# A change to a kernel

A Trainium2 kernel in raw Bass. Each change is traced through the code before it is run; then its result is given, and at the end why.

## The inputs

From the reference program:

~~~python
D_MODEL = 1024
BATCH = 1
SEQ = 512
DEPTH = 2
N_META = 16
BLOCK = 128
HEAD_DIM = 64
RWKV_WIDTH = D_MODEL // 2
FOX_WIDTH = D_MODEL - RWKV_WIDTH
RWKV_HEADS = RWKV_WIDTH // HEAD_DIM
FOX_HEADS = FOX_WIDTH // HEAD_DIM
D_FF = 2816
LORA_DECAY = 64
LORA_A = 64
LORA_V = 32
LORA_G = 160
NORM_EPS = 1e-6
LNX_EPS = 64e-5
NEG_INF = -1e30
N_RWKV_COLS = 3 * RWKV_WIDTH + LORA_DECAY + LORA_A + LORA_G
N_FOX_COLS = 3 * FOX_WIDTH + FOX_HEADS
N_COLS = N_RWKV_COLS + N_FOX_COLS
kernel_name = 'hybrid_rwkv7_fox_macaron_trunk'
_drawn_inputs = setup_inputs
def setup_inputs(seed: int = 0) -> dict:
    key = jax.random.key(seed)
    ks = jax.random.split(key, 24)
    f32 = jnp.float32
    def nrm(k, shape, scale):
        return jax.random.normal(k, shape, f32) * scale
    def unif(k, shape, lo, hi):
        return jax.random.uniform(k, shape, f32, lo, hi)
    dm1 = DEPTH - 1
    return {
        'x': nrm(ks[0], (BATCH, SEQ, D_MODEL), 1.0),
        'meta_tokens': nrm(ks[1], (N_META, D_MODEL), 1.0),
        'norm_gains': 1.0 + nrm(ks[2], (DEPTH, 6, D_MODEL), 0.02),
        'ffn_w_in': nrm(ks[3], (DEPTH, 2, D_MODEL, 2 * D_FF), D_MODEL ** -0.5),
        'ffn_w_out': nrm(ks[4], (DEPTH, 2, D_FF, D_MODEL), D_FF ** -0.5),
        'w_in': nrm(ks[5], (DEPTH, D_MODEL, N_COLS), D_MODEL ** -0.5),
        'w_in_vres': nrm(ks[6], (dm1, D_MODEL, LORA_V), D_MODEL ** -0.5),
        'shift_mu': unif(ks[7], (DEPTH, N_RWKV_COLS), 0.0, 1.0),
        'shift_mu_vres': unif(ks[8], (dm1, LORA_V), 0.0, 1.0),
        'decay_up': nrm(ks[9], (DEPTH, LORA_DECAY, RWKV_WIDTH), 0.1),
        'decay_bias': unif(ks[10], (DEPTH, RWKV_WIDTH), -6.0, -1.0),
        'iclr_up': nrm(ks[11], (DEPTH, LORA_A, RWKV_WIDTH), 0.5 * LORA_A ** -0.5),
        'iclr_bias': nrm(ks[12], (DEPTH, RWKV_WIDTH), 0.1),
        'gate_up': nrm(ks[13], (DEPTH, LORA_G, RWKV_WIDTH), LORA_G ** -0.5),
        'vres_up': nrm(ks[14], (dm1, LORA_V, RWKV_WIDTH), 0.5 * LORA_V ** -0.5),
        'vres_bias': 1.0 + nrm(ks[15], (dm1, RWKV_WIDTH), 0.1),
        'k_k': 0.85 + nrm(ks[16], (DEPTH, RWKV_WIDTH), 0.02),
        'k_a': 1.0 + nrm(ks[17], (DEPTH, RWKV_WIDTH), 0.02),
        'r_k': nrm(ks[18], (DEPTH, RWKV_HEADS, HEAD_DIM), 0.1),
        'ln_x_w': 1.0 + nrm(ks[19], (DEPTH, RWKV_WIDTH), 0.02),
        'ln_x_b': nrm(ks[20], (DEPTH, RWKV_WIDTH), 0.02),
        'forget_bias': unif(ks[21], (DEPTH, FOX_HEADS), 1.0, 6.0),
        'fox_out_gain': 1.0 + nrm(ks[22], (DEPTH, FOX_WIDTH), 0.02),
        'w_out': nrm(ks[23], (DEPTH, D_MODEL, D_MODEL), D_MODEL ** -0.5),
    }
def setup_inputs(seed=0):
    import zlib
    import numpy as np
    out = dict(_drawn_inputs(seed))
    spreads = {}
    factors = {'shift_mu_vres': 29.776,
     'iclr_bias': 3.054,
     'vres_bias': 142.48,
     'k_k': 29.22,
     'k_a': 5.579,
     'ln_x_w': 27.061,
     'ln_x_b': 59.755,
     'fox_out_gain': 12.986,
     'w_in_vres': 8.0,
     'vres_up': 8.0}
    for name, (base, spread) in spreads.items():
        noise = np.random.default_rng([zlib.crc32(name.encode()), seed]).standard_normal(out[name].shape)
        drawn = base * np.exp(spread * noise) if base else spread * noise
        out[name] = __import__('jax').numpy.asarray(drawn.astype(out[name].dtype))
    for name, factor in factors.items():
        out[name] = (out[name] * factor).astype(out[name].dtype)
    return out
~~~

## The kernel

This version passes the check below. Parts that the changes do not touch are left out, as marked.

~~~python
from contextlib import ExitStack
import numpy as np
import concourse.bass as bass
from concourse import mybir
D_MODEL = 1024
SEQ = 512
N_META = 16
DEPTH = 2
D_FF = 2816
HEAD = 64
WIDTH = 512
P = 128
T = SEQ + N_META
HT = T // 2
DT = D_MODEL // P
WT = WIDTH // P
# ... lines 17 to 20 left out
LAST = T - (N_CHUNK - 1) * CHUNK
QT = [0, 107, 214, 321, 428, 528]
NQ = len(QT) - 1
HEADS = WIDTH // HEAD
NORM_EPS = 1e-6
# ... lines 26 to 31 stand in the diff
FFN_UNITS = 2 * (FH + DT)
PROJ_UNITS = 14
WO_UNITS = DT // 2
LAYER_UNITS = 2 * FFN_UNITS + PROJ_UNITS + WO_UNITS
QF, KF, VF, R, K, V, WA, GD, MISC = 0, 4, 8, 12, 16, 20, 24, 25, 26
N_TILES = 27
FORGET_ROW = 64
GAIN, MU = 0, 6 * DT
DBIAS = MU + N_TILES - R
IBIAS, VBIAS, KKG, KAG, RKG, LNW, LNB, FOXG = (DBIAS + WT * n for n in range(1, 9))
FBIAS = FOXG + WT
N_PAR = FBIAS + 1
LEVELS = 6
IDENT, ONES, HEADSUM, CAUSAL, PAIRMASK = 0, 128, 256, 384, 512
LEVEL = PAIRMASK + 256
RESET = LEVEL + LEVELS * P
N_CONST = RESET + T
# ... lines 49 to 53 left out
def build(nc, h_in, ffn_in, ffn_out, proj, w_out, lora, params, consts, out):
    ctx = ExitStack()
    with ctx:
        def sb(name, shape, dt=F32):
            return ctx.enter_context(nc.sbuf_tensor(name, shape, dt))
        def sem(name):
            return ctx.enter_context(nc.semaphore(name))
        h = sb("h", [P, DT, T])
        raw = sb("raw", [P, 2, UNIT])
        v_first = sb("v_first", [P, WT, T])
        cst = sb("cst", [P, N_CONST])
        prm = sb("prm", [P, DEPTH * N_PAR])
        root = sb("root", [P, T])
        rs_pre = sb("rs_pre", [P, T])
        rs_post = sb("rs_post", [P, T])
# ... lines 69 to 73 left out
        with ExitStack() as low:
            def lo_sb(name, shape, dt=F32):
                return low.enter_context(nc.sbuf_tensor(name, shape, dt))
# ... lines 77 to 80 left out
            c_tok = lo_sb("c_tok", [P, NQ, HEADS])
# ... lines 82 to 93 left out
        with ExitStack() as f:
            def ff_sb(name, shape, dt=F32):
                return f.enter_context(nc.sbuf_tensor(name, shape, dt))
# ... lines 97 to 104 left out
        aa = sb("aa", [P, WT, T])
        ll = sb("ll", [P, WT, T])
        kk = sb("kk", [P, WT, T])
        bonus = sb("bonus", [P, WT, T])
        ps = ctx.enter_context(nc.psum_tensor("ps", [P, 8, 512], F32))
        def spread(ap, n):
            return ap.unsqueeze(1).broadcast_to([ap.shape[0], n, ap.shape[1]])
        def tile(i, n=1):
            return tiles[:, i * T:(i + n) * T]
        def group(i, c0=0, c1=T, p0=0, p1=P):
            return tiles[p0:p1, i * T:(i + WT) * T].rearrange("p (m t) -> p m t", m=WT)[:, :, c0:c1]
# ... lines 116 to 128 stand in the diff
        e_fwd = [e_all[:, q, 0:WT * (CHUNK + 1)].rearrange("p (m t) -> p m t", m=WT) for q in range(2)]
        e_bwd = [e_all[:, q, WT * (CHUNK + 1):].rearrange("p (m t) -> p m t", m=WT) for q in range(2)]
        shifted = [ll[:, 0:3, :].rearrange("p m t -> p (m t)")[:, q * 532:q * 532 + T + 1] for q in range(2)]
        delta = [kk[:, q, :] for q in range(2)]
        def par(l, col, p0=0, p1=P):
            return prm[p0:p1, l * N_PAR + col:l * N_PAR + col + 1]
        ident = cst[:, IDENT:IDENT + P]
        ones = cst[:, ONES:ONES + P]
        headsum = cst[:, HEADSUM:HEADSUM + P]
        ident4 = spread(ident, WT)
        def pair(b):
            return ps[:, b:b + 2, 0:HT]
        def halves(ap):
            return ap.rearrange("p (a t) -> p a t", a=2)
# ... lines 143 to 150 left out
        w_split = sem("w_split")
        unit_done = sem("unit_done")
        evacuated = sem("evacuated")
# ... lines 154 to 170 left out
        tiles_ready = sem("tiles_ready")
        dve_step = sem("dve_step")
        act_step = sem("act_step")
        shift_zero = sem("shift_zero")
        fg_exp = sem("fg_exp")
        fg_abs = sem("fg_abs")
        c_ready = sem("c_ready")
        c_turned = sem("c_turned")
        c_tok_ready = sem("c_tok_ready")
# ... lines 180 to 195 left out
        lora_in = sem("lora_in")
        ksq_ready = sem("ksq_ready")
        decay_done = sem("decay_done")
        iclr_done = sem("iclr_done")
        vres_done = sem("vres_done")
        knorm_done = sem("knorm_done")
        decay_sig = sem("decay_sig")
# ... lines 203 to 209 stand in the diff
        bd_zero = sem("bd_zero")
        e_ready = sem("e_ready")
        ar_built = sem("ar_built")
        bkv_built = sem("bkv_built")
# ... lines 214 to 248 left out
        v_mixed = sem("v_mixed")
# ... lines 250 to 254 left out
        def unit_base(l, phase):
            return l * LAYER_UNITS + {"a": 0, "proj": FFN_UNITS, "wo": FFN_UNITS + PROJ_UNITS,
                                      "b": FFN_UNITS + PROJ_UNITS + WO_UNITS}[phase]
# ... lines 258 to 315 left out
        def _(pe):
# ... lines 317 to 347 left out
            def start_unit(u, base):
                pe.wait_ge(w_split, u + (base + 1))
                wait(pe, evacuated, u + (base - 1))
            def both(bank, w, x, first=True, last=True):
                for half in range(2):
                    ins = product(ps[:, bank + half, 0:HT], w, x[:, half * HT:(half + 1) * HT], first, last)
                return ins
            def statistics(l, n, units_before):
                s = 6 * l + n
                wait(pe, evacuated, units_before)
# ... lines 358 to 360 left out
                both(norm_bank(l, n), ones, sqb[:, (DT - 1) % 2, :], False, True).then_inc(stat_done, 1)
# ... lines 362 to 387 left out
            def projection(l):
                base = unit_base(l, "proj")
                def unit(k, i):
# ... lines 391 to 396 left out
                        statistics(l, 2, base)
                    for m, ins in enumerate(products):
                        if k == 1 and m == 0:
                            pe.wait_ge(root_ready, 6 * l + 3)
# ... lines 401 to 407 stand in the diff
                    ins = pe.transpose(ps[0:n, 4 + j // 4, (j % 4) * P:(j % 4 + 1) * P], c_all[:, QT[j]:QT[j + 1]], ident)
                ins.then_inc(c_turned, 1)
                pe.wait_ge(c_tok_ready, l + 1)
            def attend(l, pr, n_piece):
                pairs = pr + l * WT
                step = pairs * (2 * NQ)
                def scores(s):
                    j, a = divmod(s, 2)
                    nk = QT[j + 1]
# ... lines 417 to 420 left out
                    else:
                        pe.wait_ge(score_read, step + (s if wide else s - 1))
# ... lines 423 to 426 left out
                def turn(s):
                    j, a = divmod(s, 2)
                    n = QT[j + 1] - QT[j]
                    pe.wait_ge(diag_ready, step + (s + 1))
                    if s == 0:
                        pe.wait_ge(vz_ready, pairs + 1)
                    else:
                        pe.wait_ge(prob_t_ready, step + s)
# ... lines 435 to 438 left out
                def values(s):
                    j, a = divmod(s, 2)
                    n = QT[j + 1] - QT[j]
                    pe.wait_ge(prob_t_ready, step + (s + 1))
                    if a == 0 and j:
                        pe.wait_ge(att_read, pairs * NQ + j)
# ... lines 445 to 450 left out
                if n_piece in (1, 3):
# ... lines 452 to 455 left out
                    both(4, ones, c_one[:, a, :]).then_inc(c_spread, 1)
                elif n_piece == 2:
                    pe.wait_ge(v_copied, pairs + 1)
                    for j in range(NQ):
                        n = QT[j + 1] - QT[j]
                        ins = pe.transpose(ps[0:n, 6 + j // 4, (j % 4) * P:(j % 4 + 1) * P], v_pair[:, QT[j]:QT[j + 1]], ident)
# ... lines 462 to 464 left out
                elif n_piece > 4:
                    s, kind = step_piece(n_piece)
                    if kind == 0 and s + 1 < 2 * NQ:
                        scores(s + 1)
                    elif kind == 1:
                        turn(s)
# ... lines 471 to 476 stand in the diff
                    n = WT * l + m
                    todo = [(WA, decay_done, decay_sig, n), (WA, iclr_done, iclr_sig, n), (MISC, vres_done, vres_sig, n - WT)]
                    for i, (src, done, read, count) in enumerate(todo[:3 if l else 2]):
                        if m:
                            pe.wait_ge(read, count)
                        both(2 * i, lora_w[:, i * WIDTH + m * P:i * WIDTH + (m + 1) * P], tile(src)).then_inc(done, 1)
                    pe.wait_ge(ksq_ready, n + 1)
# ... lines 484 to 496 stand in the diff
                if l:
                    pe.wait_ge(vres_sig, WT * l)
                pe.wait_ge(bd_zero, 2 * (l + 1))
                def chunk(c, b, n, beside):
# ... lines 501 to 504 left out
                    for pr in range(WT):
                        if pr >= 2:
                            pe.wait_ge(gram_ready, cc * WT + (pr - 1))
                        for i in range(2):
                            ins = product(ps[:, pr % 2, i * 256:(i + 1) * 256], bkv[:, b, pr, i * P:(i + 1) * P], ar[:, b, pr, :])
# ... lines 510 to 573 left out
            def head_outputs(l):
# ... lines 575 to 586 left out
                def variance(m):
# ... lines 588 to 590 left out
                    both(2 * (m % 2), headsum, aa[:, m, :]).then_inc(var_done, 1)
                def gate(m):
# ... lines 593 to 596 left out
                    both(b, gate_w[:, WIDTH + m * P:WIDTH + (m + 1) * P], tile(MISC), False, True).then_inc(g_done, 1)
# ... lines 598 to 634 left out
                units(pe, WO_UNITS, unit)
                statistics(l, 3, base + WO_UNITS - 1)
                pe.wait_ge(root_ready, 6 * l + 4)
            pe.wait_ge(cst_loaded, 16)
# ... lines 639 to 645 stand in the diff
                mixer_out(l)
                ffn(l, "b", 2 * l + 1, 4 * l + 3, 4)
        @block.scalar
        def _(act):
            eps_pre, eps_half, eps_lnx, one = (eps[:, n:n + 1] for n in range(4))
            def copy(dst, src):
                return act.activation(dst, src, ACT.Copy)
            def split_hi(cols, base, k, i=0):
# ... lines 654 to 656 left out
                copy(w_hi[:, slot(base, k), 0:cols], raw[:, slot(base, k), 0:cols]).then_inc(hi_ready, 1)
            def square(s, k, i, ap):
                if k == 0:
                    wait(act, stat_done, s)
                    act.activation(acc[:, :], ap, ACT.Square).then_inc(sq_ready, 1)
                else:
                    wait(act, acc_added, i * 2 + ((DT - 2) * s + max(k - 2, 0)))
                    act.activation(sqb[:, k % 2, :], ap, ACT.Square).then_inc(sq_ready, 1)
            def load_ln(n):
                act.activation(warm[:, n:n + 1], one, ACT.Ln)
            def inverse_root(l, n, scale, bias):
                count = 6 * l + n + 1
                act.wait_ge(stat_done, count)
                act.activation(halves(root[:, :]), pair(norm_bank(l, n)), ACT.Ln, bias=bias, scale=scale).then_inc(root_ready, 1)
                act.wait_ge(root_ready, count)
                act.activation((rs_pre, rs_post)[n % 2][:, :], root[:, :], ACT.Exp, scale=-0.5).then_inc(rs_ready, 1)
            def prepare(l, g, n, units_before):
                wait(act, unit_done, units_before)
                for m in range(DT):
# ... lines 676 to 679 left out
                    act.activation(x_hi[:, m, :], h[:, m, :], ACT.Copy, scale=par(l, GAIN + n * DT + m)).then_inc(x_hi_ready, 1)
                    square(6 * l + n, m, 0, h[:, m, :])
            def ffn(l, which, f, n):
                for fh in range(2):
                    base = unit_base(l, which) + fh * (FH + DT)
                    def unit_in(k, i):
# ... lines 686 to 695 left out
                        copy(hid_hi[:, u, :], hid[:, q, :]).then_inc(hid_hi_ready, 1)
                    def unit_out(k, i):
# ... lines 698 to 702 left out
                        if fh == 1:
                            act.wait_ge(evacuated, u + (base + FH + 1))
# ... lines 705 to 712 left out
            def projection(l):
                base = unit_base(l, "proj")
                def unit(k, i):
                    if 0 < k < PROJ_UNITS - 1:
                        split_hi(UNIT // 2 if k == PROJ_UNITS - 2 else UNIT, base, k + 1, i)
# ... lines 718 to 735 stand in the diff
                def exponent(s):
                    j, a = divmod(s, 2)
                    n = QT[j + 1] - QT[j]
                    act.wait_ge(max_ready, step + (s + 1))
                    if s >= 2:
                        act.wait_ge(prob_turned, step + (s - 1))
                    act.activation(prob[0:n, a, 0:QT[j + 1]], score[0:n, a, 0:QT[j + 1]], ACT.Exp,
                                   bias=neg_max[0:n, a:a + 1], accum_out=row_sum[0:n, a:a + 1]).then_inc(prob_ready, 1)
                def by_key(s):
                    j, a = divmod(s, 2)
                    n = QT[j + 1] - QT[j]
                    act.wait_ge(prob_turned, step + (s + 1))
                    if j:
                        act.wait_ge(att_done, pairs * NQ + j)
# ... lines 750 to 754 left out
                if n_piece == 0:
                    for a in range(2):
                        rows = slice(a * HEAD, (a + 1) * HEAD)
                        act.activation(qz[rows, a, :], tiles[rows, bass.ds((pr + QF) * T, T)], ACT.Copy, scale=HEAD ** -0.5).then_inc(q_ready, 1)
                    copy(v_pair[:, :], tiles[:, bass.ds((pr + VF) * T, T)]).then_inc(v_copied, 1)
                elif n_piece in (1, 3):
                    act.wait_ge(c_spread, pairs * 2 + (n_piece // 2 + 1))
                    copy(halves(c_key[:, n_piece // 2, :]), pair(4)).then_inc(c_key_ready, 1)
                elif n_piece == 2:
                    act.wait_ge(v_turned, pairs + 1)
                    for a in range(2):
                        cols = slice(a * HEAD, (a + 1) * HEAD)
                        copy(vz[0:QT[1], a, 0:4, cols], ps[0:QT[1], 6, :].rearrange("p (j c) -> p j c", j=4)[:, :, cols])
                        ins = copy(vz[0:T - QT[4], a, 4, cols], ps[0:T - QT[4], 7, cols])
# ... lines 769 to 771 left out
                else:
                    s, kind = step_piece(n_piece)
                    if kind == 0 and s + 1 < 2 * NQ:
                        exponent(s + 1)
                    elif kind == 1:
# ... lines 777 to 802 stand in the diff
                act.wait_ge(att_zero, l + 1)
                def prepare_chunk(c, b, n):
                    tokens = bass.ds(c * CHUNK, n)
                    act.activation(e_fwd[b][:, :, 1:n + 1], ll[:, :, tokens], ACT.Exp, scale=-DECAY)
                    act.activation(e_bwd[b][:, :, 0:n], ll[:, :, tokens], ACT.Exp, scale=DECAY).then_inc(e_ready, 1)
                    for a in range(2):
                        ins = copy(bkv[a * HEAD:(a + 1) * HEAD, b, :, 2 * P + a * HEAD:2 * P + a * HEAD + n],
                                   group(V, p0=a * HEAD, p1=(a + 1) * HEAD)[:, :, tokens])
                    ins.then_inc(v_built, 1)
                def copy4(dst, bank):
                    return copy(dst, ps[:, bank, :].rearrange("p (m c) -> p m c", m=WT))
                def chunk(c, b, n, following, beside):
                    cc = c + l * N_CHUNK
                    for pr in range(WT):
                        act.wait_ge(turned, cc * WT + (pr + 1))
                        copy(tok[:, pr, :], ps[:, 2 + pr % 2, 0:3 * P]).then_inc(tok_ready, 1)
# ... lines 819 to 840 left out
                def pair_of_chunks(pr, last):
# ... lines 842 to 844 left out
                    act.wait_ge(att_done, (pr + l * WT) * NQ + NQ)
# ... lines 846 to 848 left out
            def head_outputs(l):
                g, n = 4 * l + 2, WT * l
                def inv_root(dst, bank, bias, read):
                    act.activation(halves(dst), pair(bank), ACT.Ln, bias=bias, scale=1.0 / HEAD).then_inc(read, 1)
                act.wait_ge(mean_done, n + 1)
                for m in range(WT):
                    act.activation(ll[:, m, :], tile(QF + m), ACT.Square).then_inc(fsq_ready, 1)
                for m in range(WT):
                    act.wait_ge(oc_ready, n + m + 1)
                    act.activation(aa[:, m, :], tile(R + m), ACT.Square).then_inc(osq_ready, 1)
# ... lines 859 to 861 left out
                for m in range(WT):
                    act.activation(ll[:, m, :], ll[:, m, :], ACT.Exp, scale=-0.5).then_inc(frs_ready, 1)
                for m in range(WT):
# ... lines 865 to 867 left out
                    act.activation(aa[:, m, :], aa[:, m, :], ACT.Exp, scale=-0.5).then_inc(ors_ready, 1)
# ... lines 869 to 871 left out
            def operands(m, g, n):
                act.wait_ge(f_ready, n + m + 1)
                copy(x_hi[:, m + WT, :], tile(QF + m)).then_inc(x_hi_ready, 1)
                act.wait_ge(o_ready, n + m + 1)
                copy(x_hi[:, m, :], tile(R + m)).then_inc(x_hi_ready, 1)
            def mixer_out(l):
                base = unit_base(l, "wo")
                def unit(k, i):
# ... lines 880 to 883 left out
                    act.wait_ge(evacuated, i * 2 + (base + k + 1))
# ... lines 885 to 893 left out
            act.dma_start(cst[:, :], consts).then_inc(cst_loaded, 16)
            act.wait_ge(small_loaded, 16)
            act.wait_ge(eps_set, 4)
            split_hi(UNIT, 0, 0)
            split_hi(UNIT, 0, 1)
            for l in range(DEPTH):
                prepare(l, 0, 0, unit_base(l, "a"))
# ... lines 901 to 907 stand in the diff
                split_hi(UNIT, unit_base(l, "wo"), 0)
                head_outputs(l)
                mixer_out(l)
                prepare(l, 3, 4, unit_base(l, "b"))
                ffn(l, "b", 2 * l + 1, 4)
        @block.vector
        def _(dve):
            links = [0]
            def link(ins):
# ... lines 917 to 922 stand in the diff
                dve.tensor_tensor(w_lo[:, q, 0:cols], raw[:, q, 0:cols], w_hi[:, q, 0:cols], ALU.subtract).then_inc(w_split, 1)
            def x_lo_of(l, g, n, m):
                dve.wait_ge(x_hi_ready, DT * (4 * l + g) + m + 1)
                dve.scalar_tensor_tensor(x_lo[:, m, :], h[:, m, :], par(l, GAIN + n * DT + m), x_hi[:, m, :],
                                         ALU.mult, ALU.subtract).then_inc(x_lo_ready, 1)
            def update(l, post, y, following):
                by_pool, own = len(POOL_TILES) * (3 * l + post), (DT - len(POOL_TILES)) * (3 * l + post)
                dve.wait_ge(rs_ready, 6 * l + 2 * post + 2)
                def scale(m):
                    dve.tensor_tensor(y[:, m, :], y[:, m, :], rs_post[:, :], ALU.mult).then_inc(y_scaled_dve, 1)
                todo = [m for m in range(DT) if m not in POOL_TILES]
                scale(todo[0])
                for m in range(DT):
# ... lines 936 to 943 left out
                    dve.scalar_tensor_tensor(h[:, m, :], y[:, m, :], par(l, GAIN + (2 * post + 1) * DT + m), h[:, m, :],
                                             ALU.mult, ALU.add).then_inc(h_ready, 1)
# ... lines 946 to 948 left out
            def ffn(l, which, f, n):
                for fh in range(2):
                    base = unit_base(l, which) + fh * (FH + DT)
                    def unit_in(k, i):
# ... lines 953 to 961 left out
                        dve.tensor_tensor(halves(gs[:, q, :]), pair(4 * q), halves(rs_pre[:, :]), ALU.mult).then_inc(gs_ready, 1)
                        dve.wait_ge(unit_done, u + (base + 1))
                        dve.tensor_tensor(halves(us[:, q, :]), pair(4 * q + 2), halves(rs_pre[:, :]), ALU.mult).then_inc(evacuated, 1)
                        dve.wait_ge(hid_hi_ready, e)
                        dve.tensor_tensor(hid_lo[:, u, :], hid[:, q, :], hid_hi[:, u, :], ALU.subtract).then_inc(hid_lo_ready, 1)
                    def unit_out(k, i):
# ... lines 968 to 973 left out
                        if fh == 0:
                            dve.tensor_copy(halves(y_ffn[:, u, :]), pair(4 * q)).then_inc(evacuated, 1)
                        else:
                            dve.tensor_tensor(halves(y_ffn[:, u, :]), pair(4 * q), halves(y_ffn[:, u, :]), ALU.add).then_inc(evacuated, 1)
# ... lines 978 to 981 left out
            def projection(l):
# ... lines 983 to 986 left out
                def heads_unit(k, i):
# ... lines 988 to 994 left out
                    ins.then_inc(evacuated, 1)
                def shifted_unit(k, i):
# ... lines 997 to 1000 left out
                    wait(dve, tiles_ready, i * 4 + (15 * l + 2 * k - R))
                    for j in range(1 if single else 2):
                        ins = dve.tensor_tensor(halves(shifted[j][:, 1:T + 1]), pair(4 * slot(base, k) + 2 * j), halves(rs_pre[:, :]), ALU.mult)
                    ins.then_inc(evacuated, 1)
                    for j in range(1 if single else 2):
                        number = 2 * k + j - R
                        dve.wait_ge(delta_ready, i * 4 + (15 * l + number + 1))
                        if isinstance(i, int):
                            dst, mu = tile(R + number), par(l, MU + number)
                        else:
                            dst = tiles[:, bass.ds((i * 4 + (R + number)) * T, T)]
                            mu = prm[:, bass.ds(i * 4 + (l * N_PAR + MU + number), 1)]
                        dve.scalar_tensor_tensor(dst, delta[j], mu, shifted[j][:, 1:T + 1], ALU.mult, ALU.add).then_inc(tiles_ready, 1)
                for j in range(2):
# ... lines 1015 to 1030 stand in the diff
                def soft(s):
                    j, a = divmod(s, 2)
                    nk = QT[j + 1]
                    n = nk - QT[j]
                    dve.wait_ge(scored, step + (s + 1))
                    c_query = c_tok[0:n, j, bass.ds(pr * 2 + a, 1)]
                    if nk <= 512:
                        dve.scalar_tensor_tensor(score[0:n, a, 0:nk], ps[0:n, 4 + a, 0:nk], c_query, c_key[0:n, a, 0:nk],
                                                 ALU.add, ALU.add).then_inc(score_read, 1)
                    else:
                        dve.scalar_tensor_tensor(halves(score[0:n, a, :]), ps[0:n, 4:6, 0:HT], c_query, halves(c_key[0:n, a, :]),
                                                 ALU.add, ALU.add).then_inc(score_read, 1)
                    dve.wait_ge(score_read, step + (s + 1))
                    own = score[0:n, a, QT[j]:nk]
                    dve.tensor_tensor(own, own, cst[0:n, CAUSAL:CAUSAL + n], ALU.add).then_inc(masked, 1)
                    dve.wait_ge(masked, step + (s + 1))
                    dve.tensor_reduce(neg_max[0:n, a:a + 1], score[0:n, a, 0:nk], AX.X, ALU.max, negate=True).then_inc(max_ready, 1)
                def scale(s):
                    j, a = divmod(s, 2)
                    n = QT[j + 1] - QT[j]
                    dve.wait_ge(prob_ready, step + (s + 1))
                    dve.reciprocal(inv_sum[0:n, a:a + 1], row_sum[0:n, a:a + 1]).then_inc(inv_ready, 1)
                    dve.wait_ge(inv_ready, step + (s + 1))
                    if s >= 2:
                        dve.wait_ge(prob_turned, step + (s - 1))
                    dve.tensor_scalar(diag[0:n, a, 0:n], cst[0:n, IDENT:IDENT + n], inv_sum[0:n, a:a + 1], None, ALU.mult).then_inc(diag_ready, 1)
                if n_piece == 0:
                    for a in range(2):
                        dve.tensor_scalar(c_one[:, a, :], c_all[:, :], cst[:, bass.ds(pr * 2 + (IDENT + FORGET_ROW + a), 1)], -1.0,
                                          ALU.mult, ALU.mult).then_inc(c_one_ready, 1)
                elif n_piece == 4:
                    soft(0)
                elif n_piece > 4:
                    s, kind = step_piece(n_piece)
                    j, a = divmod(s, 2)
                    if kind == 0:
                        scale(s)
                        if s + 1 < 2 * NQ:
                            soft(s + 1)
                    elif kind == 2 and a == 1:
                        n = QT[j + 1] - QT[j]
# ... lines 1072 to 1105 stand in the diff
                    dve.memset(e_fwd[b][:, :, 0:1], 1.0)
                dve.memset(hs, 0.0)
                dve.memset(ar[:, :, :, :], 0.0).then_inc(bd_zero, 1)
                dve.wait_ge(bd_zero, 2 * (l + 1))
                def build_ar(c, b, n, cc):
                    tokens = bass.ds(c * CHUNK, n)
                    dve.wait_ge(e_ready, cc + 1)
                    for a in range(2):
                        rows = slice(a * HEAD, (a + 1) * HEAD)
                        dve.scalar_tensor_tensor(ar[rows, b, :, a * HEAD:a * HEAD + n], kk[rows, :, tokens], -1.0, e_fwd[b][rows, :, 0:n], ALU.mult, ALU.mult)
                        ins = dve.tensor_tensor(ar[rows, b, :, P + a * HEAD:P + a * HEAD + n],
                                                group(R, p0=a * HEAD, p1=(a + 1) * HEAD)[:, :, tokens], e_fwd[b][rows, :, 1:n + 1], ALU.mult)
# ... lines 1118 to 1120 left out
                def chunk(c, b, n, following, beside):
                    cc = c + l * N_CHUNK
                    for pr in range(WT):
                        dve.wait_ge(gram_done, cc * WT + (pr + 1))
                        dve.tensor_tensor(gm[:, pr, :].rearrange("p (i c) -> p i c", i=2), ps[:, pr % 2, :].rearrange("p (i c) -> p i c", i=2),
                                          spread(cst[:, PAIRMASK:PAIRMASK + 256], 2), ALU.mult).then_inc(gram_ready, 1)
                    beside(0)
                    dve.wait_ge(off_ready, cc * LEVELS + 1)
                    dve.tensor_tensor(ym, uo, ident4, ALU.add).then_inc(y_ready, 1)
                    dve.wait_ge(z0_done, cc + 1)
                    dve.tensor_tensor(zm, bank4(0), ident4, ALU.add).then_inc(z_ready, 1)
                    beside(1)
                    for v in range(1, LEVELS):
                        beside(2 * v)
                        if v < LEVELS - 1:
                            dve.wait_ge(zd_done, cc * 4 + v)
                            dve.tensor_tensor(zm, bank4(2), zm, ALU.add).then_inc(z_ready, 1)
                        dve.wait_ge(yd_done, cc * 5 + v)
                        dve.tensor_tensor(ym, bank4(3), ym, ALU.add).then_inc(y_ready, 1)
# ... lines 1140 to 1145 left out
                    dve.tensor_tensor(hs, bank4(3), hs, ALU.add).then_inc(h_added, 1)
                    dve.wait_ge(h_added, cc + 1)
                    dve.tensor_tensor(hs, hs, e_fwd[b][:, :, n:n + 1].broadcast_to([P, WT, P]), ALU.mult).then_inc(state_ready, 1)
                    beside(14)
                def pair_of_chunks(pr, last):
# ... lines 1151 to 1153 left out
                    dve.wait_ge(prob_turned, (pr + l * WT) * (2 * NQ) + 2 * NQ)
# ... lines 1155 to 1157 left out
            def head_outputs(l):
                g, n = 4 * l + 2, WT * l
                def lows(m):
                    for i, (src, k) in enumerate(((tile(QF + m), m + WT), (tile(R + m), m))):
                        dve.wait_ge(x_hi_ready, DT * g + 2 * m + i + 1)
                        dve.tensor_tensor(x_lo[:, k, :], src, x_hi[:, k, :], ALU.subtract).then_inc(x_lo_ready, 1)
                for m in range(WT):
                    dve.wait_ge(mean_done, n + m + 1)
                    dve.scalar_tensor_tensor(halves(tile(R + m)), pair(2 * (m % 2)), -1.0 / HEAD, halves(tile(R + m)), ALU.mult, ALU.add).then_inc(oc_ready, 1)
                for m in range(WT):
                    o, of = tile(R + m), tile(QF + m)
                    dve.wait_ge(frs_ready, n + m + 1)
                    dve.scalar_tensor_tensor(of, of, par(l, FOXG + m), ll[:, m, :], ALU.mult, ALU.mult).then_inc(f_ready, 1)
# ... lines 1171 to 1175 left out
                    dve.tensor_tensor(halves(o), halves(o), pair(4 + 2 * (m % 2)), ALU.mult).then_inc(o_ready, 1)
# ... lines 1177 to 1179 left out
            def mixer_out(l):
                base = unit_base(l, "wo")
                for k in range(WO_UNITS):
# ... lines 1183 to 1187 left out
                    ins.then_inc(evacuated, 1)
# ... lines 1189 to 1197 left out
                dve.wait_ge(h_loaded[m], 16)
                x_lo_of(0, 0, 0, m)
            dve.wait_ge(cst_loaded, 16)
            for l in range(DEPTH):
# ... lines 1202 to 1208 stand in the diff
                head_outputs(l)
                mixer_out(l)
                update(l, 1, y_mix, (l, 3, 4))
                ffn(l, "b", 2 * l + 1, 4)
                update(l, 2, y_ffn, (l + 1, 0, 0) if l + 1 < DEPTH else None)
        @block.gpsimd
        def _(pool):
            def add_squares(s, k, i=0):
# ... lines 1217 to 1221 left out
                pool.tensor_tensor(acc[:, :], acc[:, :], sqb[:, k % 2, :], ALU.add).then_inc(acc_added, 1)
            def ffn(l, which, f, n):
                for m in range(DT):
                    add_squares(6 * l + n, m)
                for fh in range(2):
                    base = unit_base(l, which) + fh * (FH + DT)
                    def unit_in(k, i):
                        u, q = i * 2 + k, slot(base, k)
                        pool.wait_ge(sg_ready, u + (FH * (2 * f + fh) + 1))
                        pool.wait_ge(evacuated, u + (base + 1))
                        pool.tensor_tensor(hid[:, q, :], sg[:, q, :], us[:, q, :], ALU.mult).then_inc(hid_ready, 1)
# ... lines 1233 to 1235 left out
            def scale_y(l, post, y):
                pool.wait_ge(rs_ready, 6 * l + 2 * post + 2)
                for m in POOL_TILES:
                    pool.tensor_tensor(y[:, m, :], y[:, m, :], rs_post[:, :], ALU.mult).then_inc(y_scaled, 1)
            def projection(l):
                for m in range(DT):
                    add_squares(6 * l + 2, m)
                base = unit_base(l, "proj")
                def unit(k, i):
                    pool.wait_ge(evacuated, i * 2 + (base + k + 1))
# ... lines 1246 to 1253 stand in the diff
                    tokens = bass.ds(c * CHUNK, n)
                    pool.wait_ge(e_ready, cc + 1)
                    for a in range(2):
                        rows = slice(a * HEAD, (a + 1) * HEAD)
                        for i, src in enumerate((aa[rows, :, :], group(K, p0=a * HEAD, p1=(a + 1) * HEAD))):
                            pool.tensor_tensor(bkv[rows, b, :, i * P + a * HEAD:i * P + a * HEAD + n], src[:, :, tokens],
                                               e_bwd[b][rows, :, 0:n], ALU.mult).then_inc(bkv_built, 1)
                            pool.wait_ge(bkv_built, cc * 4 + (2 * a + i + 1))
                def chunk(c, b, n, following):
                    cc = c + l * N_CHUNK
                    pool.wait_ge(gram_ready, cc * WT + WT)
                    for v in range(LEVELS):
# ... lines 1266 to 1270 left out
                        pool.tensor_tensor(uo, gm[:, :, 0:P], spread(cst[:, LEVEL + v * P:LEVEL + (v + 1) * P], WT), ALU.mult).then_inc(off_ready, 1)
# ... lines 1272 to 1280 left out
            for l in range(DEPTH):
# ... lines 1282 to 1284 left out
                pool.wait_ge(evacuated, unit_base(l, "wo"))
                pool.wait_ge(tiles_ready, 15 * (l + 1))
# ... lines 1287 to 1310 left out
def lay_out(x, meta_tokens, norm_gains, ffn_w_in, ffn_w_out, w_in, w_in_vres, shift_mu, shift_mu_vres,
# ... lines 1312 to 1332 left out
    wo = w_out.reshape(DEPTH, DT, P, WO_UNITS, 2, P).transpose(0, 3, 2, 4, 1, 5).reshape(DEPTH, WO_UNITS, P, UNIT)
# ... lines 1334 to 1364 left out
~~~

## The check

Each version is built for the chip and then run in the instruction-level simulator with its race detector on. The run must end, and the outputs must be finite and agree with the reference within bounds. A version can fail by a data race, a semaphore race, a deadlock, NaN or inf, wrong values, a read of memory that it has not written, or a refusal by the build. The simulator fills memory that was never written with NaN and refuses most reads of bytes that still belong to an earlier tile.

## Change 1, to the kernel above

~~~diff
--- before.py
+++ after.py
@@ -26,6 +26,7 @@
 LNX_EPS = 64e-5
 DECAY = float(np.exp(-0.5))
 NEG = -1e30
+BONUS_BANKS = (0, 2, 6, 4)
 POOL_TILES = (0, 2, 4)
 UNIT = 16 * P
 OUT_UNIT = FH * P
@@ -116,13 +117,15 @@
         ym, zm, qm, uo, rb, sa, hs = (work[:, n, :, :] for n in range(7))
         lora_w = gm[:, :, :].rearrange("p m c -> p (m c)")[:, 0:3 * WIDTH]
         spare = work[:, :, :, :].rearrange("p n m c -> p (n m c)")
-        tmp = [spare[:, n * T:(n + 1) * T] for n in range(3)]
-        k_square = [spare[:, n * T:(n + 1) * T] for n in (3, 4)]
+        v_weight = [spare[:, n * T:(n + 1) * T] for n in range(WT)]
+        k_inverse = [root[:, :], rs_post[:, :]] + [spare[:, n * T:(n + 1) * T] for n in (4, 5)]
         gate_w = tiles[:, KF * T:KF * T + 2 * WIDTH]
         y_mix = tiles[:, KF * T:(KF + DT) * T].rearrange("p (m t) -> p m t", m=DT)
         slots = raw[:, :, :].rearrange("p q c -> p (q c)")
         prob, c_one, c_key = (slots[:, 2 * n * T:2 * (n + 1) * T].rearrange("p (a t) -> p a t", a=2) for n in range(3))
         v_pair = slots[:, 6 * T:7 * T]
+        k_square = [prob[:, q, :] for q in range(2)]
+        v_mix = [c_one[:, q, :] for q in range(2)]
         score = sqb
         c_all = acc
         fg = score
@@ -203,7 +206,9 @@
         iclr_sig = sem("iclr_sig")
         vres_sig = sem("vres_sig")
         kmax_ready = sem("kmax_ready")
-        kroot_ready = sem("kroot_ready")
+        kln_ready = sem("kln_ready")
+        kinv_ready = sem("kinv_ready")
+        v_step = sem("v_step")
         rk_ready = sem("rk_ready")
         bonus_done = sem("bonus_done")
         bonus_ready = sem("bonus_ready")
@@ -401,7 +406,8 @@
                     ins.then_inc(unit_done, 1)
                 units(pe, PROJ_UNITS, unit)
             def forget_gates(l):
-                pe.wait_ge(evacuated, unit_base(l, "wo"))
+                if l:
+                    pe.wait_ge(vres_sig, WT * l)
                 pe.wait_ge(c_ready, l + 1)
                 for j in range(NQ):
                     n = QT[j + 1] - QT[j]
@@ -471,6 +477,7 @@
                     elif kind == 2:
                         values(s)
             def low_rank(l):
+                pe.wait_ge(evacuated, unit_base(l, "wo"))
                 pe.wait_ge(lora_loaded, 16 * (l + 1))
                 pe.wait_ge(lora_in, 3 * (l + 1))
                 for m in range(WT):
@@ -484,13 +491,14 @@
                     if m:
                         pe.wait_ge(kmax_ready, n)
                     both(6, headsum, k_square[m % 2]).then_inc(knorm_done, 1)
+                pe.wait_ge(decay_sig, WT * (l + 1))
                 pe.wait_ge(iclr_sig, WT * (l + 1))
-                for m in range(WT):
-                    n = WT * l + m
-                    pe.wait_ge(rk_ready, n + 1)
-                    if m >= 2:
-                        pe.wait_ge(bonus_ready, n - 1)
-                    both(2 * (m % 2), headsum, bonus[:, m, :]).then_inc(bonus_done, 1)
+                pe.wait_ge(kmax_ready, WT * (l + 1))
+                for m in range(WT):
+                    if m == WT - 1:
+                        forget_gates(l)
+                    pe.wait_ge(rk_ready, WT * l + m + 1)
+                    both(BONUS_BANKS[m], headsum, bonus[:, m, :]).then_inc(bonus_done, 1)
             def chunks(l):
                 pe.wait_ge(bonus_ready, WT * (l + 1))
                 pe.wait_ge(kmax_ready, WT * (l + 1))
@@ -639,7 +647,6 @@
             for l in range(DEPTH):
                 ffn(l, "a", 2 * l, 4 * l, 0)
                 projection(l)
-                forget_gates(l)
                 low_rank(l)
                 chunks(l)
                 head_outputs(l)
@@ -718,18 +725,6 @@
                     if k == 0:
                         inverse_root(l, 2, 1.0 / D_MODEL, eps_pre)
                 units(act, PROJ_UNITS, unit)
-            def forget_gates(l):
-                row = slice(FORGET_ROW, FORGET_ROW + HEADS)
-                act.wait_ge(fg_abs, l + 1)
-                act.activation(fg[row, 1, :], fg[row, 1, :], ACT.Exp).then_inc(act_step, 1)
-                act.wait_ge(act_step, l + 1)
-                act.activation(fg[row, 1, :], fg[row, 1, :], ACT.Ln, bias=one[row, :]).then_inc(fg_exp, 1)
-                act.wait_ge(c_turned, l + 1)
-                for j in range(NQ):
-                    n = QT[j + 1] - QT[j]
-                    c0 = (j % 4) * P + FORGET_ROW
-                    ins = copy(c_tok[0:n, j, :], ps[0:n, 4 + j // 4, c0:c0 + HEADS])
-                ins.then_inc(c_tok_ready, 1)
             def attend(l, pr, n_piece):
                 pairs = pr + l * WT
                 step = pairs * (2 * NQ)
@@ -777,26 +772,47 @@
                         by_key(s)
             def low_rank(l):
                 act.wait_ge(evacuated, unit_base(l, "wo"))
+                act.wait_ge(w_split, unit_base(l, "wo"))
                 act.wait_ge(tiles_ready, 15 * (l + 1))
+                def square_k(m):
+                    if m >= 2:
+                        act.wait_ge(knorm_done, WT * l + m - 1)
+                    act.activation(k_square[m % 2], tile(K + m), ACT.Square, scale=par(l, KKG + m)).then_inc(ksq_ready, 1)
+                act.activation(tile(GD), tile(GD), ACT.Sigmoid).then_inc(lora_in, 1)
                 act.activation(tile(WA)[0:64, :], tile(WA)[0:64, :], ACT.Tanh).then_inc(lora_in, 1)
-                act.activation(tile(GD), tile(GD), ACT.Sigmoid).then_inc(lora_in, 1)
                 act.activation(tile(MISC)[0:32, :], tile(MISC)[0:32, :], ACT.Sigmoid).then_inc(lora_in, 1)
+                square_k(0)
+                square_k(1)
                 for m in range(WT):
                     n = WT * l + m
-                    if m >= 2:
-                        act.wait_ge(knorm_done, n - 1)
-                    act.activation(k_square[m % 2], tile(K + m), ACT.Square, scale=par(l, KKG + m)).then_inc(ksq_ready, 1)
                     act.wait_ge(decay_done, n + 1)
                     act.activation(halves(ll[:, m, :]), pair(0), ACT.Sigmoid, bias=par(l, DBIAS + m)).then_inc(decay_sig, 1)
                     act.wait_ge(iclr_done, n + 1)
                     act.activation(halves(aa[:, m, :]), pair(2), ACT.Sigmoid, bias=par(l, IBIAS + m)).then_inc(iclr_sig, 1)
-                    act.wait_ge(kmax_ready, n + 1)
-                    act.activation(root[:, :], tmp[1], ACT.Sqrt).then_inc(kroot_ready, 1)
                     if l:
                         act.wait_ge(vres_done, n - WT + 1)
-                        if m:
-                            act.wait_ge(v_mixed, n - WT)
-                        act.activation(halves(tmp[0]), pair(4), ACT.Sigmoid, bias=par(l, VBIAS + m)).then_inc(vres_sig, 1)
+                        act.activation(halves(v_weight[m]), pair(4), ACT.Sigmoid, bias=par(l, VBIAS + m)).then_inc(vres_sig, 1)
+                    else:
+                        act.activation(v_first[:, m, :], tile(V + m), ACT.Copy)
+                    if m < 2:
+                        square_k(m + 2)
+                row = slice(FORGET_ROW, FORGET_ROW + HEADS)
+                act.wait_ge(fg_abs, l + 1)
+                act.activation(fg[row, 1, :], fg[row, 1, :], ACT.Exp).then_inc(act_step, 1)
+                act.wait_ge(act_step, l + 1)
+                act.activation(fg[row, 1, :], fg[row, 1, :], ACT.Ln, bias=one[row, :]).then_inc(fg_exp, 1)
+                for m in range(WT):
+                    act.wait_ge(kmax_ready, WT * l + m + 1)
+                    act.activation(k_inverse[m], k_inverse[m], ACT.Ln).then_inc(kln_ready, 1)
+                for m in range(WT):
+                    act.wait_ge(kln_ready, WT * l + m + 1)
+                    act.activation(k_inverse[m], k_inverse[m], ACT.Exp, scale=-0.5).then_inc(kinv_ready, 1)
+                act.wait_ge(c_turned, l + 1)
+                for j in range(NQ):
+                    n = QT[j + 1] - QT[j]
+                    c0 = (j % 4) * P + FORGET_ROW
+                    ins = copy(c_tok[0:n, j, :], ps[0:n, 4 + j // 4, c0:c0 + HEADS])
+                ins.then_inc(c_tok_ready, 1)
             def chunks(l):
                 act.wait_ge(bonus_ready, WT * (l + 1))
                 act.wait_ge(bd_zero, 2 * (l + 1))
@@ -901,7 +917,6 @@
                 ffn(l, "a", 2 * l, 0)
                 prepare(l, 1, 2, unit_base(l, "proj"))
                 projection(l)
-                forget_gates(l)
                 low_rank(l)
                 chunks(l)
                 act.wait_ge(mean_done, WT * l + 1)
@@ -917,6 +932,10 @@
                 links[0] += 1
                 ins.then_inc(dve_step, 1)
                 dve.wait_ge(dve_step, links[0])
+            def step(ins):
+                links[0] += 1
+                ins.then_inc(dve_step, 1)
+                return links[0]
             def split_lo(cols, base, k, i=0):
                 q = slot(base, k)
                 dve.wait_ge(hi_ready, i * 2 + (base + k + 1))
@@ -1015,16 +1034,6 @@
                     link(dve.memset(shifted[j][:, 0:1], 0.0))
                 units(dve, R // 2, heads_unit)
                 units(dve, PROJ_UNITS - R // 2, shifted_unit, R // 2)
-            def forget_gates(l):
-                row = slice(FORGET_ROW, FORGET_ROW + HEADS)
-                link(dve.memset(c_all[:, :], 0.0))
-                dve.wait_ge(tiles_ready, 15 * (l + 1))
-                link(dve.tensor_scalar(fg[row, 0, :], tile(MISC)[row, :], par(l, FBIAS, FORGET_ROW, FORGET_ROW + HEADS), None, ALU.add))
-                dve.scalar_tensor_tensor(fg[row, 1, :], fg[row, 0, :], -1.0, fg[row, 0, :], ALU.mult, ALU.min).then_inc(fg_abs, 1)
-                dve.wait_ge(fg_exp, l + 1)
-                link(dve.scalar_tensor_tensor(fg[row, 0, :], fg[row, 0, :], 0.0, fg[row, 1, :], ALU.min, ALU.subtract))
-                dve.tensor_tensor_scan(c_all[row, :], cst[row, ONES:ONES + 1].broadcast_to([HEADS, T]), fg[row, 0, :], 0.0,
-                                       ALU.mult, ALU.add).then_inc(c_ready, 1)
             def attend(l, pr, n_piece):
                 pairs = pr + l * WT
                 step = pairs * (2 * NQ)
@@ -1072,34 +1081,43 @@
                         dve.wait_ge(att_done, pairs * NQ + (j + 1))
                         dve.tensor_copy(tiles[:, bass.ds((pr + QF) * T + QT[j], n)], ps[:, 7, 0:n]).then_inc(att_read, 1)
             def low_rank(l):
+                row = slice(FORGET_ROW, FORGET_ROW + HEADS)
+                link(dve.memset(c_all[:, :], 0.0))
+                dve.wait_ge(tiles_ready, 15 * (l + 1))
+                link(dve.tensor_scalar(fg[row, 0, :], tile(MISC)[row, :], par(l, FBIAS, FORGET_ROW, FORGET_ROW + HEADS), None, ALU.add))
+                dve.scalar_tensor_tensor(fg[row, 1, :], fg[row, 0, :], -1.0, fg[row, 0, :], ALU.mult, ALU.min).then_inc(fg_abs, 1)
                 for m in range(WT):
                     n = WT * l + m
+                    k, b = tile(K + m), bonus[:, m, :]
                     dve.wait_ge(decay_sig, n + 1)
-                    link(dve.tensor_tensor_scan(ll[:, m, :], cst[:, RESET:RESET + T], ll[:, m, :], 0.0, ALU.mult, ALU.add))
-                    link(dve.tensor_scalar(kk[:, m, :], tile(K + m), par(l, KKG + m), None, ALU.mult))
+                    step(dve.tensor_tensor_scan(ll[:, m, :], cst[:, RESET:RESET + T], ll[:, m, :], 0.0, ALU.mult, ALU.add))
+                    kk_scaled = step(dve.tensor_scalar(kk[:, m, :], k, par(l, KKG + m), None, ALU.mult))
+                    dve.wait_ge(iclr_sig, n + 1)
+                    a_scaled = step(dve.tensor_scalar(b, aa[:, m, :], 1.0, par(l, KAG + m), ALU.subtract, ALU.mult))
                     dve.wait_ge(knorm_done, n + 1)
-                    dve.tensor_scalar(halves(tmp[1]), pair(6), 1e-24, None, ALU.max).then_inc(kmax_ready, 1)
-                    dve.wait_ge(kroot_ready, n + 1)
-                    link(dve.reciprocal(tmp[2], root[:, :]))
-                    link(dve.tensor_tensor(kk[:, m, :], kk[:, m, :], tmp[2], ALU.mult))
-                    dve.wait_ge(iclr_sig, n + 1)
-                    link(dve.tensor_scalar(tmp[2], aa[:, m, :], 1.0, par(l, KAG + m), ALU.subtract, ALU.mult))
-                    dve.wait_ge(ksq_ready, n + 1)
-                    link(dve.scalar_tensor_tensor(tile(K + m), tmp[2], 1.0, tile(K + m), ALU.add, ALU.mult))
-                    link(dve.tensor_tensor(aa[:, m, :], kk[:, m, :], aa[:, m, :], ALU.mult))
-                    if l == 0:
-                        link(dve.tensor_copy(v_first[:, m, :], tile(V + m)))
-                    else:
-                        dve.wait_ge(vres_sig, n - WT + 1)
-                        link(dve.tensor_tensor(tmp[2], v_first[:, m, :], tile(V + m), ALU.subtract))
-                        dve.tensor_tensor(tmp[2], tmp[2], tmp[0], ALU.mult).then_inc(v_mixed, 1)
-                        dve.wait_ge(v_mixed, n - WT + 1)
-                        link(dve.tensor_tensor(tile(V + m), tile(V + m), tmp[2], ALU.add))
-                    dve.scalar_tensor_tensor(bonus[:, m, :], tile(R + m), par(l, RKG + m), tile(K + m), ALU.mult, ALU.mult).then_inc(rk_ready, 1)
+                    dve.tensor_scalar(halves(k_inverse[m]), pair(6), 1e-24, None, ALU.max).then_inc(kmax_ready, 1)
+                    dve.wait_ge(dve_step, max(kk_scaled, a_scaled))
+                    link(dve.scalar_tensor_tensor(k, b, 1.0, k, ALU.add, ALU.mult))
+                    dve.scalar_tensor_tensor(b, tile(R + m), par(l, RKG + m), k, ALU.mult, ALU.mult).then_inc(rk_ready, 1)
+                dve.wait_ge(fg_exp, l + 1)
+                link(dve.scalar_tensor_tensor(fg[row, 0, :], fg[row, 0, :], 0.0, fg[row, 1, :], ALU.min, ALU.subtract))
+                dve.tensor_tensor_scan(c_all[row, :], cst[row, ONES:ONES + 1].broadcast_to([HEADS, T]), fg[row, 0, :], 0.0,
+                                       ALU.mult, ALU.add).then_inc(c_ready, 1)
+                normed = []
+                for m in range(WT):
+                    dve.wait_ge(kinv_ready, WT * l + m + 1)
+                    normed.append(step(dve.tensor_tensor(kk[:, m, :], kk[:, m, :], k_inverse[m], ALU.mult)))
+                    if m:
+                        dve.wait_ge(dve_step, normed[m - 1])
+                        step(dve.tensor_tensor(aa[:, m - 1, :], kk[:, m - 1, :], aa[:, m - 1, :], ALU.mult))
+                dve.wait_ge(dve_step, normed[-1])
+                link(dve.tensor_tensor(aa[:, WT - 1, :], kk[:, WT - 1, :], aa[:, WT - 1, :], ALU.mult))
                 for m in range(WT):
                     n = WT * l + m
                     dve.wait_ge(bonus_done, n + 1)
-                    dve.tensor_tensor(halves(bonus[:, m, :]), pair(2 * (m % 2)), halves(tile(V + m)), ALU.mult).then_inc(bonus_ready, 1)
+                    if l:
+                        dve.wait_ge(v_mixed, n - WT + 1)
+                    dve.tensor_tensor(halves(bonus[:, m, :]), pair(BONUS_BANKS[m]), halves(tile(V + m)), ALU.mult).then_inc(bonus_ready, 1)
                 dve.wait_ge(bonus_ready, WT * (l + 1))
             def chunks(l):
                 for b in range(2):
@@ -1202,7 +1220,6 @@
                 ffn(l, "a", 2 * l, 0)
                 update(l, 0, y_ffn, (l, 1, 2))
                 projection(l)
-                forget_gates(l)
                 low_rank(l)
                 chunks(l)
                 split_lo(UNIT, unit_base(l, "wo"), 0)
@@ -1246,8 +1263,22 @@
                     for j in range(1 if k == PROJ_UNITS - 1 else 2):
                         pool.tensor_tensor(delta[j], shifted[j][:, 0:T], shifted[j][:, 1:T + 1], ALU.subtract).then_inc(delta_ready, 1)
                 units(pool, PROJ_UNITS - R // 2, unit, R // 2)
+            def mix_values(l):
+                for m in range(WT):
+                    n = WT * (l - 1) + m
+                    v, mix = tile(V + m), v_mix[m % 2]
+                    if m >= 2:
+                        pool.wait_ge(v_mixed, n - 1)
+                    pool.tensor_tensor(mix, v_first[:, m, :], v, ALU.subtract).then_inc(v_step, 1)
+                    pool.wait_ge(v_step, 2 * n + 1)
+                    pool.wait_ge(vres_sig, n + 1)
+                    pool.tensor_tensor(mix, mix, v_weight[m], ALU.mult).then_inc(v_step, 1)
+                    pool.wait_ge(v_step, 2 * n + 2)
+                    pool.tensor_tensor(v, v, mix, ALU.add).then_inc(v_mixed, 1)
             def chunks(l):
                 pool.memset(bkv[:, :, :, :], 0.0).then_inc(bd_zero, 1)
+                if l:
+                    mix_values(l)
                 pool.wait_ge(bd_zero, 2 * (l + 1))
                 pool.wait_ge(bonus_ready, WT * (l + 1))
                 def build_bk(c, b, n, cc):
~~~

### Trace

1. The diff in order.
- Constant `BONUS_BANKS`.
- `tmp` is gone. `v_weight` takes `spare` 0:2112. `k_inverse` is `root`, `rs_post`, `spare` 2112:2640 and 2640:3168. `k_square` moves into `prob` (raw columns 0:1056) and `v_mix` into `c_one` (1056:2112).
- Semaphores: `kroot_ready` out; `kln_ready`, `kinv_ready`, `v_step` in.
- PE: `forget_gates` runs before the last bonus product; the bonus products take banks 0, 2, 6, 4.
- ScalarE: forget gates join `low_rank`; squares run early; the root becomes Ln then Exp; layer 0 copies `v_first`.
- VectorE: forget gates join `low_rank`, many `link`s become `step`s, normalisation moves to a second loop.
- GpSimd: `mix_values` takes over the value mix.

2. Sizes. `work` has 7*4*128 = 3584 columns, and the last slice ends at 6*528 = 3168. `raw` has 4096 columns, and `v_mix` ends at 2112. Nothing new is allocated. `hs` is 3072:3584 and shares bytes with `k_inverse[3]`; `dve.memset(hs, 0.0)` comes in the same engine's `chunks`, after a `link` that follows the last read of `k_inverse[3]`. The overlap is ordered.

3. Is `raw` free when the squares write it? ScalarE has `act.wait_ge(w_split, unit_base(l, "wo"))`. `start_unit` waits for `w_split` u+base+1, so the last projection unit brings the count to exactly that base; the next split comes after `chunks`. The wait is reachable, and both split readers are done. GpSimd waits `evacuated` to the same base, which implies `unit_done` and so `w_split`. The DMA lines for the next raw load are left out; `prob` and `c_one` are already written in `attend`, which starts later, behind `bonus_ready`.

4. The square ring. `square_k(0)` and `square_k(1)` run at once. At m=0, `square_k(2)` waits `knorm_done` 4l+1, and PE's norm 0 needs only `ksq_ready` 4l+1. At m=1, `square_k(3)` waits 4l+2; PE's norm 1 needs `kmax_ready` 4l+1, which VectorE gives after `decay_sig`, `iclr_sig` and `knorm_done` of m=0. No cycle forms, and slot m%2 is rewritten only after PE read it.

5. VectorE lost its wait on `ksq_ready` before rewriting `tile(K + m)`. Does ScalarE still read that tile? `dve.wait_ge(knorm_done, n + 1)` stands before the rewrite, and PE issued that product after `pe.wait_ge(ksq_ready, n + 1)`. The wait is carried through PE. The reads of k by `kk_scaled` and of b from `a_scaled` are closed by `dve.wait_ge(dve_step, max(kk_scaled, a_scaled))`; this count is raised by VectorE alone, so reaching it means all earlier steps finished. The following `link` orders k before the product that fills `b` for PE.

6. `root` and `rs_post` now get VectorE writes. ScalarE's last read of `root` is the Exp that raises `rs_ready` and fills `rs_pre`; the projection evacuations read `rs_pre`, and ScalarE's `decay_sig`, which VectorE awaits, is raised after that on its strict FIFO queue. `rs_post` is read by GpSimd in `scale_y`; GpSimd later raises `delta_ready`, awaited in `shifted_unit`. Both reads are ahead of the write.

7. Inverse norm. `kmax_ready` 4l+m+1 opens Ln in place, `kln_ready` opens Exp, `kinv_ready` opens VectorE's multiply. Exp(-0.5*Ln(max(s, 1e-24))) equals 1/sqrt(max(s, 1e-24)), the old value. Second loop: if `normed[0]` is x, `normed[1]` is x+1, the wait is for x, then `aa` 0 takes x+2 and `normed[2]` is x+3. The last wait and `link` cover m=3. GpSimd reads `aa` only after `bonus_ready`, which VectorE raises later.

8. PSUM. The decay product uses banks 0-1, iclr 2-3, vres 4-5, norms 6-7. Before bonus products PE waits `decay_sig`, `iclr_sig` and `kmax_ready` at 4(l+1), freeing 0-3 and 6-7. The transposes enter banks 4-5: for l=1 PE waits `vres_sig` 4, its full count; for l=0 the start wait on `evacuated` covers the projection's use. Bonus m=3 uses banks 4-5 after `pe.wait_ge(c_tok_ready, l + 1)`, which ScalarE raises with its last copy. The VectorE reads of banks 0, 2 and 6 touch no bank that PE is then writing. The Trainium skill's PSUM page counts two engines in one bank and quadrant as a collision; no such pair is left unordered here.

9. Can this chain hang? PE at m=3 needs `c_ready`, from VectorE after its first loop and `fg_exp`. `fg_exp` comes from ScalarE after its own loop, which needs only PE's first loop and VectorE's `fg_abs`, raised at the start. ScalarE then needs `kmax_ready` (given in VectorE's first loop), then `c_turned` from PE. VectorE's second loop needs only `kinv_ready`. Each wait points to work earlier in some queue, so the suspicion of a cycle is dropped.

10. `c_tok` is read by VectorE in `soft`, with its ScalarE writer moved. VectorE's `bonus_done` for m=3 follows PE's `c_tok_ready` wait, so the tokens are there. `c_all` keeps its memset with `link` before the scan. ScalarE's sigmoid on `tile(MISC)[0:32, :]` and VectorE's read of rows 64:72 share no partition.

11. GpSimd mix, l=1, n = m. m=0: subtract, `v_step` 1, `vres_sig` 1, multiply, `v_step` 2, add, `v_mixed` 1. m=2 waits `v_mixed` 1 before reusing `v_mix[0]`. m=3 ends at `v_step` 8, `v_mixed` 4. The skill's GPSIMD page warns that consecutive Pool instructions are no barrier between cores; here each dependent pair has its own wait. All operands lie in SBUF, legal for that engine. VectorE waits `v_mixed` n-3 before using `tile(V + m)` in the bonus, and its `c_one` writes come later still.

12. `v_first` in layer 0 is copied by ScalarE with no increment. Is it landed for GpSimd in layer 1? Later ScalarE increments such as `fg_exp`, on the strict FIFO queue, lead through PE and VectorE to layer 1's `evacuated`, which GpSimd awaits. All four tiles, 528 columns each, are written before that. ScalarE's `tiles_ready` wait covers the source.

13. Removed waits: `kroot_ready` goes with its only printed user; ScalarE's old wait on `v_mixed` guarded one shared `tmp[0]`, now four separate `v_weight` slices. `lora_in` still reaches 3(l+1).

14. Weighing. No printed line leaves a pair unordered or a count short. The riskiest new access is the bonus product for m=3 in banks 4-5, just used for transposes; `pe.wait_ge(c_tok_ready, l + 1)` closes it. Next is `v_mix` over raw slots, closed by the `evacuated` wait and `v_mixed`. Residual doubt lies with the left-out DMA lines for raw. The forecast is a pass.

Verdict before the run: it passes the check (chance of passing: 88 in 100).

### Result

The version passed the check.

## Why change 1 passed

A near version deadlocked:

~~~text
DeadlockException: Deadlock detected!
simulate(): machine quiescent with 7 timeline(s) still parked — deadlock:
  Core 0: DVE waits for PL, PL waits for DVE.
  The program has branches, so an instruction said to be still to come may never run.
  Core 0: DVE is stuck at I-17866 (TensorTensor, kernel.py:1120): v_mixed (Sem216) is 0 and must be >= 1. PL I-19698 (TensorTensor, kernel.py:1277) would add 1, but comes 3 instructions after I-19693, where PL is stuck; 3 more instructions would add to it.
[cut]
~~~

From that version to this one:

~~~diff
--- before.py
+++ after.py
@@ -1278,7 +1278,7 @@
             def chunks(l):
                 pool.memset(bkv[:, :, :, :], 0.0).then_inc(bd_zero, 1)
-                pool.wait_ge(bd_zero, 2 * (l + 1))
                 if l:
                     mix_values(l)
+                pool.wait_ge(bd_zero, 2 * (l + 1))
                 pool.wait_ge(bonus_ready, WT * (l + 1))
                 def build_bk(c, b, n, cc):
~~~

The easiest place to break is GpSimd's `chunks` in layer 1, where `mix_values(l)` stands between the memset of `bkv` and `pool.wait_ge(bd_zero, 2 * (l + 1))`.

At l=1 that wait needs 4. Layer 0 gives 2 and GpSimd's own memset the third. The fourth comes from VectorE's `dve.memset(ar[:, :, :, :], 0.0).then_inc(bd_zero, 1)`, in `chunks`, after `low_rank`. But `low_rank` ends in the bonus loop, which in layer 1 holds at `dve.wait_ge(v_mixed, n - WT + 1)`, that is `v_mixed` 1 at m=0. Only `mix_values` raises `v_mixed`. With the mix first, GpSimd raises `v_mixed` to 4 before it waits for VectorE's memset.

The near version puts the `bd_zero` wait first. VectorE then needs `v_mixed` 1, GpSimd needs `bd_zero` 4, and neither can be raised. The message agrees: DVE is stuck with `v_mixed` at 0, and PL I-19698 would add 1 but lies behind I-19693. The message does not name the semaphore at I-19693; from the lines that differ it is likely `bd_zero`. The three further increments are m=1 to 3. Layer 0 is untouched, since neither the mix nor the `v_mixed` wait runs there.

The deciding rule, from the code: a wait must not stand ahead of work that its own incrementer awaits before it increments. The pass settles nothing about the chip, which was not run.

The trace in hindsight. Step 11 came nearest: its counts hold (`v_step` 8, `v_mixed` 4), and it says VectorE waits on `v_mixed`. It never places the mix against GpSimd's `bd_zero` wait. Step 9 tests the PE, ScalarE and VectorE chain for a cycle and leaves GpSimd out, so the `bd_zero`/`v_mixed` pair went unchecked. The riskiest access named in step 14, banks 4-5, is rightly closed by `pe.wait_ge(c_tok_ready, l + 1)`, but is not where the near version broke.

Step 3 rested in part on left-out DMA lines for `raw`; the run shows no fault there in the simulator.

To carry over. When work moves to another engine and its result is awaited there, look at each wait ahead of the moved block: check that the engine raising that semaphore does not first need the block's own result, in every layer.
